# A change to a kernel

A Trainium2 kernel in Tile for eight cores. Each change is traced through the code before it is run; then its result is given, and at the end why.

## The reference

~~~python
import jax, jax.numpy as jnp
from jax import lax
import numpy as np
D_MODEL = 1024
BATCH = 1
SEQ = 1024
DEPTH = 1
CHUNK = 64
Q_BLOCK = 128
SB_HEADS = 8
SB_HEAD_DIM = 64
SB_WIDTH = SB_HEADS * SB_HEAD_DIM
HG_HEADS = 4
HG_HEAD_DIM = 128
HG_WIDTH = HG_HEADS * HG_HEAD_DIM
N_BRANCH = 2
D_FF = 4 * D_MODEL
IN_COLS = 3 * SB_WIDTH + 4 * HG_WIDTH + N_BRANCH * D_MODEL
EPS = 1e-6
kernel_name = "hybrid_stickbreak_hgrn2_gated_merge"
def rmsnorm(x, g):
    xf = x.astype(jnp.float32)
    y = xf * lax.rsqrt(jnp.mean(xf * xf, axis=-1, keepdims=True) + EPS)
    return y * g.astype(jnp.float32)
def split_heads(t, n_heads):
    b, s, w = t.shape
    return t.reshape(b, s, n_heads, w // n_heads).transpose(0, 2, 1, 3)
def merge_heads(t):
    b, h, s, d = t.shape
    return t.transpose(0, 2, 1, 3).reshape(b, s, h * d)
def stick_breaking_attention(q, k, v):
    b, h, s, dh = q.shape
    nb = s // Q_BLOCK
    scale = dh ** -0.5
    qb = q.reshape(b, h, nb, Q_BLOCK, dh).transpose(2, 0, 1, 3, 4)
    kpos = jnp.arange(s)
    def block(args):
        qi, i = args
        qpos = i * Q_BLOCK + jnp.arange(Q_BLOCK)
        z = jnp.einsum('bhqd,bhkd->bhqk', qi, k) * scale
        mask = kpos[None, :] < qpos[:, None]
        log_beta = jax.nn.log_sigmoid(z)
        log_rem = jnp.where(mask, log_beta - z, 0.0)
        between = lax.cumsum(log_rem, axis=3, reverse=True) - log_rem
        w = jnp.where(mask, jnp.exp(log_beta + between), 0.0)
        return jnp.einsum('bhqk,bhkd->bhqd', w, v)
    out = lax.map(block, (qb, jnp.arange(nb)))
    return out.transpose(1, 2, 0, 3, 4).reshape(b, h, s, dh)
def hgrn2_chunkwise(q, k, v, log_f):
    b, h, s, dk = q.shape
    dv = v.shape[-1]
    nc = s // CHUNK
    def to_chunks(t):
        return t.reshape(b, h, nc, CHUNK, t.shape[-1]).transpose(2, 0, 1, 3, 4)
    qc, kc, vc, gc = to_chunks(q), to_chunks(k), to_chunks(v), to_chunks(log_f)
    causal = jnp.arange(CHUNK)[:, None] >= jnp.arange(CHUNK)[None, :]
    def step(state, inp):
        qi, ki, vi, gi = inp
        bcum = jnp.cumsum(gi, axis=2)
        diff = bcum[:, :, :, None, :] - bcum[:, :, None, :, :]
        decay = jnp.exp(jnp.where(causal[:, :, None], diff, -jnp.inf))
        scores = jnp.einsum('bhtd,bhsd,bhtsd->bhts', qi, ki, decay)
        o = jnp.einsum('bhts,bhse->bhte', scores, vi) \
            + jnp.einsum('bhtd,bhde->bhte', qi * jnp.exp(bcum), state)
        b_last = bcum[:, :, -1:, :]
        k_dec = ki * jnp.exp(b_last - bcum)
        state = jnp.exp(b_last[:, :, 0, :])[..., None] * state \
            + jnp.einsum('bhsd,bhse->bhde', k_dec, vi)
        return state, o
    s0 = jnp.zeros((b, h, dk, dv), jnp.float32)
    _, o = lax.scan(step, s0, (qc, kc, vc, gc))
    return o.transpose(1, 2, 0, 3, 4).reshape(b, h, s, dv)
def hybrid_layer(x, layer, norm1_g, w_in, b_gate, lb_logits, hg_norm_g, w_o_sb, w_o_hg, w_out,
                 norm2_g, w_ff1, w_ff2):
    f32 = jnp.float32
    xn = rmsnorm(x, norm1_g[layer])
    u = xn @ w_in[layer].astype(f32)
    c = np.cumsum([SB_WIDTH, SB_WIDTH, SB_WIDTH, HG_WIDTH, HG_WIDTH, HG_WIDTH, HG_WIDTH, D_MODEL])
    q_sb, k_sb, v_sb, f_raw, i_hg, q_hg, g_hg, gate_sb, gate_hg = jnp.split(u, list(c), axis=-1)
    o_sb = stick_breaking_attention(split_heads(q_sb, SB_HEADS), split_heads(k_sb, SB_HEADS),
                                    split_heads(v_sb, SB_HEADS))
    o_sb = merge_heads(o_sb)
    lb_all = jnp.cumsum(jax.nn.softmax(lb_logits.astype(f32), axis=0), axis=0)
    lb = lb_all[layer]
    sig = jax.nn.sigmoid(f_raw)
    f = lb + (1.0 - lb) * sig
    log_f = jnp.log(f)
    k_hg = (1.0 - lb) * jax.nn.sigmoid(-f_raw)
    o_hg = hgrn2_chunkwise(split_heads(jax.nn.silu(q_hg), HG_HEADS), split_heads(k_hg, HG_HEADS),
                           split_heads(i_hg, HG_HEADS), split_heads(log_f, HG_HEADS))
    o_hg = rmsnorm(o_hg, hg_norm_g[layer].reshape(HG_HEADS, 1, HG_HEAD_DIM))
    o_hg = merge_heads(o_hg) * jax.nn.silu(g_hg)
    bg = b_gate[layer].astype(f32)
    g_a = jax.nn.sigmoid(gate_sb + bg[:D_MODEL])
    g_b = jax.nn.sigmoid(gate_hg + bg[D_MODEL:])
    merged = g_a * (o_sb @ w_o_sb[layer].astype(f32)) + g_b * (o_hg @ w_o_hg[layer].astype(f32))
    h = x.astype(f32) + merged @ w_out[layer].astype(f32)
    hn = rmsnorm(h, norm2_g[layer])
    a = jnp.square(jax.nn.relu(hn @ w_ff1[layer].astype(f32)))
    h = h + a @ w_ff2[layer].astype(f32)
    return h
def setup_float32(seed: int = 0) -> dict:
    key = jax.random.key(0)
    ks = jax.random.split(key, 14)
    f32 = jnp.float32
    def nrm(k, shape, fan_in):
        return jax.random.normal(k, shape, f32) * (fan_in ** -0.5)
    return {
        "x": jax.random.normal(ks[0], (BATCH, SEQ, D_MODEL), f32),
        "norm1_g": 1.0 + 0.05 * jax.random.normal(ks[1], (DEPTH, D_MODEL), f32),
        "w_in": nrm(ks[2], (DEPTH, D_MODEL, IN_COLS), D_MODEL),
        "b_gate": 0.05 * jax.random.normal(ks[3], (DEPTH, N_BRANCH * D_MODEL), f32),
        "lb_logits": 0.5 * jax.random.normal(ks[4], (DEPTH + 1, HG_WIDTH), f32),
        "hg_norm_g": 1.0 + 0.05 * jax.random.normal(ks[5], (DEPTH, HG_WIDTH), f32),
        "w_o_sb": nrm(ks[6], (DEPTH, SB_WIDTH, D_MODEL), SB_WIDTH),
        "w_o_hg": nrm(ks[7], (DEPTH, HG_WIDTH, D_MODEL), HG_WIDTH),
        "w_out": nrm(ks[8], (DEPTH, D_MODEL, D_MODEL), D_MODEL),
        "norm2_g": 1.0 + 0.05 * jax.random.normal(ks[9], (DEPTH, D_MODEL), f32),
        "w_ff1": nrm(ks[10], (DEPTH, D_MODEL, D_FF), D_MODEL),
        "w_ff2": nrm(ks[11], (DEPTH, D_FF, D_MODEL), D_FF),
        "final_g": 1.0 + 0.05 * jax.random.normal(ks[12], (D_MODEL,), f32),
    }
def reference_float32(x, norm1_g, w_in, b_gate, lb_logits, hg_norm_g, w_o_sb, w_o_hg, w_out,
              norm2_g, w_ff1, w_ff2, final_g):
    h = x.astype(jnp.float32)
    for layer in range(DEPTH):
        h = hybrid_layer(h, layer, norm1_g, w_in, b_gate, lb_logits, hg_norm_g, w_o_sb, w_o_hg,
                         w_out, norm2_g, w_ff1, w_ff2)
    return rmsnorm(h, final_g).astype(x.dtype)
_drawn_inputs = setup_float32
def setup_float32(seed=0):
    import zlib
    import numpy as np
    out = dict(_drawn_inputs(seed))
    spreads = {}
    factors = {'b_gate': 6.422, 'lb_logits': 2.921, 'hg_norm_g': 3.533}
    for name, (base, spread) in spreads.items():
        noise = np.random.default_rng([zlib.crc32(name.encode()), seed]).standard_normal(out[name].shape)
        drawn = base * np.exp(spread * noise) if base else spread * noise
        out[name] = __import__('jax').numpy.asarray(drawn.astype(out[name].dtype))
    for name, factor in factors.items():
        out[name] = (out[name] * factor).astype(out[name].dtype)
    return out
def setup_inputs():
    return {k: jnp.asarray(v).astype(jnp.bfloat16) for k, v in setup_float32(0).items()}
def reference(**inputs):
    out = reference_float32(**{k: v.astype(jnp.float32) for k, v in inputs.items()})
    return jax.tree.map(lambda v: v.astype(jnp.bfloat16), out)
~~~

## The kernel

This version passes the check below. Parts that the changes do not touch are left out, as marked.

~~~python
from concourse import mybir
import concourse.bass as bass
from concourse.libnrt import get_dma_mask_from_physical, logical_to_physical_core_id
from concourse.replica_groups import CoreAddress
from concourse.masks import make_identity, make_upper_triangular, make_lower_triangular
BF = mybir.dt.bfloat16
F = mybir.dt.float32
AF = mybir.ActivationFunctionType
ALU = mybir.AluOpType
EPS = 1e-6
GROUPS = [list(range(8))]
NEG = -30000.0
CLAMP = 80.0
NW1 = 17
NW2 = 18
PRE = 6
FA = 8
FB = 7
MID = 14
XA = 640
BIG = 1.0e30
def input_shard_spec():
    return {"x": (None, ("core_a", "core_b", "hbm"), None)}
class Buf:
    def __init__(self, cls, make):
        self.cls, self.make, self.tile, self.users = cls, make, None, 0
    def get(self):
        if self.tile is None:
            self.tile = self.make()
        return self.tile
class Plan:
    ENGS = ("PE", "ACT", "DVE", "POOL", "NET")
    LAT = {"PE": 0.2, "ACT": 0.14, "DVE": 0.12, "POOL": 0.15, "NET": 0.0}
    def __init__(self, caps):
        self.ops, self.writer, self.caps = [], {}, dict(caps)
    def op(self, eng, dur, fn, reads=(), writes=(), bufs=(), hold=()):
        deps = {self.writer[n] for n in list(reads) + list(writes) if n in self.writer}
        i = len(self.ops)
        engs = (eng,) if isinstance(eng, str) else eng
        durs = dur if isinstance(dur, tuple) else (dur,) * len(engs)
        self.ops.append(dict(engs=engs, durs=durs, fn=fn, deps=deps, bufs=list(bufs)))
        for b in list(bufs) + list(hold):
            b.users += 1
        for n in writes:
            self.writer[n] = i
        return i
    def emit(self, order):
        assert sorted(i for i, _ in order) == list(range(len(self.ops)))
        done = set()
        for i, e in order:
            o = self.ops[i]
            assert o["deps"] <= done and self.ENGS[e] in o["engs"]
            done.add(i)
            if o["fn"] is not None:
                o["fn"](self.ENGS[e])
def kernel(tc, ins, outs):
    nc = tc.nc
    out = outs[0]
    x = ins["x"]
    w_in = ins["w_in"][0]
    pid = nc.partition_id()
    half = pid % 2
    hp = (pid // 2) * 2
    hd = pid // 2
    def sync_dep(later, earlier):
        tc.add_manual_dep(later.ins, earlier.ins.name, mybir.DependencyInfo(mybir.DependencyClass.Sync, mybir.DependencyReason.DATA), reason="pace")
    def order_dep(later, earlier):
        tc.add_manual_dep(later.ins, earlier.ins.name, mybir.DependencyInfo(mybir.DependencyClass.NoSync, mybir.DependencyReason.DATA), reason="order")
    import contextlib
    es = contextlib.ExitStack()
    per = es.enter_context(tc.sbuf_pool(name="per", bufs=1))
    psum = es.enter_context(tc.psum_pool(name="psum", bufs=1))
    def mm_bank(dt=F, n=512):
        return psum.tile([128, n], dt, tag="mm", bufs=2, name="mmb")
    def z_bank():
        return psum.tile([128, 512], F, tag="z", bufs=4, name="zb")
    W1 = per.tile([128, 8, 4096], BF, tag="W1", name="W1")
    WOS = per.tile([128, 4, 1024], BF, tag="WOS", name="WOS")
    WOH = per.tile([128, 4, 1024], BF, tag="WOH", name="WOH")
    WOUT = per.tile([128, 8, 1024], BF, name="WOUT")
    ident = per.tile([128, 128], BF, name="ident")
    ones = per.tile([128, 128], BF, name="ones")
    prmT = per.tile([128, 40], F, name="prmT")
    xT = per.tile([128, 8, 128], BF, name="xT")
    gT_all = per.tile([128, 8, 2, 128], BF, name="gT_all")
    oR = per.tile([128, 2, 4, 128], BF, name="oR")
    epst = per.tile([128, 1], F, name="epst")
    ph1 = tc.sbuf_pool(name="ph1", bufs=1)
    p1 = ph1.__enter__()
    apool = tc.sbuf_pool(name="att", bufs=1)
    ap = apool.__enter__()
    earlyA = tc.sbuf_pool(name="earlyA", bufs=1, side="right")
    pa = earlyA.__enter__()
    xnT = pa.tile([128, 8, 8, 128], BF, name="xnT")
    orecv = per.tile([128, 2, 8, 128], BF, name="orecv")
    st_all = per.tile([128, 8, 128], BF, name="st_all")
    ccm = tc.collective(replica_groups=GROUPS, shared_outs=[xnT[:], gT_all[:], orecv[:], st_all[:]], sems=8)
    cc = ccm.__enter__()
    nc.scalar.preload_act_table_set("natural_log_exp_and_others")
    whi = pa.tile([128, 8, 128], BF, name="whi")
    wsb = pa.tile([128, 8, 192], BF, name="wsb")
    wg = pa.tile([128, 8, 256], BF, name="wg")
    prm = pa.tile([24, 128], BF, name="prm")
    prm2 = pa.tile([16, 128], BF, name="prm2")
    wh = [pa.tile([128, 8, 128], BF, name="wh%d" % n) for n in range(3)] + [whi]
    earlyX = tc.sbuf_pool(name="earlyX", bufs=1, side="right")
    px = earlyX.__enter__()
    xo = px.tile([128, 1024], BF, name="xo")
    nc.sync.dma_start(out=xo[:, 0:XA], in_=x[0][:, 0:XA])
    nc.scalar.dma_start(out=xo[:, XA:1024], in_=x[0][:, XA:1024])
    nc.scalar.dma_start(out=WOS[:, 0, 0:512], in_=ins["w_o_sb"][0][0:128, 0:512])
    nc.scalar.dma_start(out=prm[0:8, :], in_=ins["norm1_g"][0].rearrange("(a b) -> a b", b=128))
    nc.scalar.dma_start(out=prm[8:16, :], in_=ins["norm2_g"][0].rearrange("(a b) -> a b", b=128))
    wv3 = w_in.rearrange("(c p) f -> p c f", p=128)
    def load_wh(n):
        off = (1536, 2560, 3072, 2048)[n]
        return nc.sync.dma_start(out=wh[n][:], in_=wv3[:, :, bass.ds(hd * 128 + off, 128)])
    def load_sb(n):
        return nc.sync.dma_start(out=wsb[:, :, n * 64:(n + 1) * 64], in_=wv3[:, :, bass.ds(pid * 64 + n * 512, 64)])
    for n in range(3):
        load_sb(n)
    load_wh(0)
    nc.vector.memset(prm2[:], 0.0)
    nc.sync.dma_start(out=prm2[0:2, :], in_=ins["lb_logits"][:, bass.ds(hd * 128, 128)])
    nc.sync.dma_start(out=prm2[2:4, :], in_=ins["b_gate"][0, bass.ds(pid * 256, 256)].rearrange("(a b) -> a b", b=128))
    nc.sync.dma_start(out=prm2[4:5, :], in_=ins["hg_norm_g"][0:1, bass.ds(hd * 128, 128)])
    nc.vector.memset(ones[:], 1.0)
    make_identity(nc, ident[:])
    nc.gpsimd.dma_start(out=prm[16:24, :], in_=ins["final_g"].rearrange("(a b) -> a b", b=128))
    nc.vector.memset(epst[:], EPS)
    wb = z_bank()
    def warm(n, after=None):
        for _ in range(n):
            m_ = nc.tensor.matmul(wb[:, 0:128], lhsT=ones[:], rhs=ones[:], start=True, stop=True, skip_group_check=True)
            if after is not None:
                order_dep(m_, after)
        return m_
    w_ = warm(26)
    pp = mm_bank(BF, 1024)
    order_dep(nc.tensor.transpose(pp[:, 0:24], prm[:], ident[0:24, 0:24]), w_)
    nc.scalar.copy(prmT[:, 0:24], pp[:, 0:24])
    g1T = prmT[:, 0:8]
    g2T = prmT[:, 8:16]
    xnm = px.tile([128, 8, 128], BF, name="xnm")
    ss = p1.tile([128, 2], F, name="ss")
    xnv = xnm[:].rearrange("p c f -> p (c f)")
    nc.scalar.activation(xnv[:, 0:XA], xo[:, 0:XA], AF.Square, accum_out=ss[:, 0:1])
    nc.vector.tensor_tensor_reduce(xnv[:, XA:1024], xo[:, XA:1024], xo[:, XA:1024], 1.0 / 1024, EPS, ALU.mult, ALU.add, ss[:, 1:2])
    rs = p1.tile([128, 1], F, name="rs")
    nc.scalar.activation(rs[:], ss[:, 0:1], AF.Ln, scale=1.0 / 1024, bias=ss[:, 1:2])
    nc.scalar.activation(rs[:], rs[:], AF.Exp, scale=-0.5)
    xn = px.tile([128, 1024], BF, name="xn")
    pts = [psum.tile([128, 1024], BF, tag="z", bufs=4, name="pt") for _ in range(2)]
    for n, (a, b) in enumerate(((0, 2), (2, 8))):
        nc.vector.tensor_scalar(xn[:, a * 128:b * 128], xo[:, a * 128:b * 128], rs[:], None, op0=ALU.mult)
        for c in range(a, b):
            t_ = nc.tensor.transpose(pts[n][:, c * 128:(c + 1) * 128], xn[:, c * 128:(c + 1) * 128], ident[:])
    for q in range(4):
        cs = slice(q * 2, q * 2 + 2)
        ev = nc.vector.tensor_tensor(xnm[:, cs, :], pts[min(q, 1)][:].rearrange("p (c f) -> p c f", f=128)[:, cs, :],
                                g1T[:, cs].unsqueeze(2).to_broadcast([128, 2, 128]), op=ALU.mult)
        inc = cc.remote_dma_broadcast_einops(xnT[:, cs, :, :], xnm[:, cs, :], remote_sem=cc.sems[q], repeat="R p c f -> S p c R f")
    pt2 = mm_bank(BF, 1024)
    for c in range(8):
        m_ = nc.tensor.transpose(pt2[:, c * 128:(c + 1) * 128], xo[:, c * 128:(c + 1) * 128], ident[:])
        order_dep(m_, t_)
    nc.scalar.copy(xT[:].rearrange("p c f -> p (c f)"), pt2[:])
    w_ = warm(24, m_)
    loads = [load_wh(1), load_wh(3), load_wh(2)]
    sync_dep(loads[0], ev)
    loads.append(nc.sync.dma_start(out=wg[:], in_=wv3[:, :, bass.ds(pid * 256 + 3584, 256)]))
    lbd = p1.tile([128, 1], F, name="lbd")
    for q in range(4):
        cc.wait_inc(cc.sems[q], inc, acquire=[xnT[:, q * 2:q * 2 + 2, :, :]])
    earlyX.__exit__(None, None, None)
    earlyB = tc.sbuf_pool(name="earlyB", bufs=1, side="right", reuse_waits="tile")
    wp = earlyB.__enter__()
    ut = p1.tile([128, 128], BF, name="ut")
    make_upper_triangular(nc, ut[:], val=1.0, diag=False)
    negtri = p1.tile([128, 128], BF, name="negtri")
    make_lower_triangular(nc, negtri[:], val=-1.0, diag=True)
    negm = p1.tile([128, 128], BF, name="negm")
    make_lower_triangular(nc, negm[:], val=NEG, diag=True)
    negones = p1.tile([128, 128], BF, name="negones")
    nc.vector.memset(negones[:], -1.0)
    mb = p1.tile([128, 128], BF, name="mb")
    nc.gpsimd.memset(mb[:], 1.0)
    mb3 = mb[:].rearrange("p (n w) -> p n w", w=8)
    nc.gpsimd.affine_select(out=mb3, in_=mb3, pattern=[[-8, 16], [0, 8]], compare_op=ALU.is_ge, fill=0.0, base=0, channel_multiplier=1)
    nc.gpsimd.affine_select(out=mb3, in_=mb3, pattern=[[8, 16], [1, 8]], compare_op=ALU.is_ge, fill=0.0, base=0, channel_multiplier=-1)
    m8 = p1.tile([128, 128], BF, name="m8")
    nc.gpsimd.memset(m8[:], 0.0)
    m83 = m8[:].rearrange("p (n w) -> p n w", w=16)
    nc.gpsimd.memset(m83[:, :, 8:16], 1.0)
    nc.gpsimd.affine_select(out=m83, in_=m83, pattern=[[-16, 8], [0, 16]], compare_op=ALU.is_ge, fill=0.0, base=0, channel_multiplier=1)
    nc.gpsimd.affine_select(out=m83, in_=m83, pattern=[[16, 8], [0, 16]], compare_op=ALU.is_ge, fill=0.0, base=7, channel_multiplier=-1)
    par = p1.tile([128, 8], F, name="par")
    nc.gpsimd.memset(par[:], 0.0)
    nc.gpsimd.memset(par[:].rearrange("p (a b) -> p a b", b=2)[:, :, 1:2], 1.0)
    flO = p1.tile([128, 1], F, name="flO")
    nc.vector.tensor_copy(flO[:], par[:, bass.ds(pid, 1)])
    flE = p1.tile([128, 1], F, name="flE")
    nc.vector.tensor_scalar(flE[:], flO[:], -1.0, 1.0, op0=ALU.mult, op1=ALU.add)
    def load(dst, src, depth=4):
        d = nc.sync.dma_start(out=dst, in_=src)
        sync_dep(d, loads[-depth])
        loads.append(d)
    def stream(dst, src, piece):
        n = dst.shape[1]
        for a in range(0, n, piece):
            load(dst[:, a:a + piece, :], src[a * 128:(a + piece) * 128, :].rearrange("(a p) f -> p a f", p=128))
    load(WOS[:, 0, 512:1024], ins["w_o_sb"][0][0:128, 512:1024])
    stream(WOS[:, 1:4], ins["w_o_sb"][0][128:512], 1)
    stream(WOH, ins["w_o_hg"][0], 1)
    stream(WOUT, ins["w_out"][0], 1)
    def load_w1(i):
        a, hh = divmod(i, 4)
        load(W1[:, a, hh * 1024:(hh + 1) * 1024], ins["w_ff1"][0, a * 128:(a + 1) * 128, hh * 1024:(hh + 1) * 1024])
    for i in range(NW1):
        load_w1(i)
    xnf = xnT[:].rearrange("p c a f -> p c (a f)")
    QT = p1.tile([128, 1024], BF, name="QT")
    KT = p1.tile([128, 1024], BF, name="KT")
    order_dep(nc.vector.memset(KT[64:128, :], 0.0), ev)
    xo_off = bass.ds(half * 4, 4)
    osend = p1.tile([128, 2, 8, 128], BF, name="osend")
    order_dep(nc.vector.memset(osend[:, 0], 0.0), ev)
    incs, exps, last_pv = {}, [None], [None]
    Sz = [[p1.tile([128, 512], BF, name="Sx%d%d" % (g, j)) for j in range(2)] for g in range(2)]
# ... lines 230 to 232 left out
    gsend = p1.tile([128, 2, 8, 128], BF, name="gsend")
    vp = p1.tile([128, 8, 128], BF, name="vp")
    kT = p1.tile([128, 512], BF, name="kT")
    qT = p1.tile([128, 512], BF, name="qT")
    ggT = p1.tile([128, 512], BF, name="ggT")
    iv = p1.tile([128, 4, 128], BF, name="iv")
    Bx = p1.tile([128, 513], F, name="Bx")
    nc.gpsimd.memset(Bx[:, 0:1], 0.0)
    B = Bx[:, 1:513]
    sT = p1.tile([128, 4, 128], BF, name="sT")
    dec = p1.tile([128, 4], F, name="dec")
    S = p1.tile([128, 4, 128], F, name="S")
    Sb = p1.tile([128, 4, 128], BF, name="Sb")
    Sin = p1.tile([128, 128], BF, name="Sin")
    lb = p1.tile([128, 1], F, name="lb")
    omlb = p1.tile([128, 1], F, name="omlb")
    P = Plan({"mm": 2, "z": 4, "oT0": 1, "oT1": 1, "ze": 2, "sp": 4, "wt": 2, "D": 3, "E": 3, "xc": 2, "sg": 2,
              "ki": 1, "qi": 1, "qG": 1, "qb": 1, "S0": 2, "S1": 2, "X64": 1, "X32": 1, "X16": 1, "X8": 1})
    def new(cls):
# ... lines 252 to 257 left out
        if cls in ("oT0", "oT1"):
            return Buf(cls, lambda: psum.tile([128, 512], F, tag=cls, name=cls))
        if cls == "ze":
            return Buf(cls, lambda: ap.tile([128, 512], F, tag="ze", bufs=2, name="e"))
        if cls == "sp":
            return Buf(cls, lambda: ap.tile([128, 512], BF, tag="sp", bufs=4, name="sp"))
        if cls == "wt":
            return Buf(cls, lambda: ap.tile([128, 512], BF, tag="wt", bufs=2, name="wt"))
        if cls == "D":
            return Buf(cls, lambda: p1.tile([128, 512], F, tag="D", bufs=3, name="D"))
        if cls in ("xc", "sg"):
            return Buf(cls, lambda: wp.tile([128, 512], F, tag=cls, bufs=2, name=cls))
        if cls == "E":
            return Buf(cls, lambda: wp.tile([128, 512], BF, tag="E", bufs=3, name="E"))
        if cls in ("ki", "qi", "qG", "qb", "X64", "X32", "X16", "X8"):
            return Buf(cls, lambda: wp.tile([128, 512], BF, tag=cls, name=cls))
        return Buf(cls, lambda: None)
    MM = 0.263
# ... lines 276 to 279 left out
    DP = ("DVE", "POOL")
    def vg(e):
        return nc.gpsimd if e == "POOL" else nc.vector
    for nm, t_ in (("prm2", 8.8), ("xn0", 8.0), ("xn1", 9.45), ("xn2", 10.9), ("xn3", 12.35), ("whq", 14.4), ("whi", 15.9), ("whg", 17.4), ("wg", 18.9)):
        P.op("NET", t_, None, writes=[nm])
    def copy(e, out_, in_):
        return nc.scalar.copy(out_, in_) if e == "ACT" else nc.vector.tensor_copy(out_, in_)
    def v3(ap_):
        return ap_.rearrange("p (c f) -> p c f", f=128)
    bp = new("mmb")
    def par_tr(e):
        nc.tensor.transpose(bp.get()[:, 0:16], prm2[:], ident[0:16, 0:16])
    def par_copy(e):
        nc.vector.tensor_copy(prmT[:, 24:40], bp.get()[:, 0:16])
        nc.vector.tensor_tensor(lbd[:], prmT[:, 24:25], prmT[:, 25:26], op=ALU.subtract)
    def par_exp(e):
        for t_, sc_ in ((lb, -1.0), (omlb, 1.0)):
            nc.scalar.activation(t_[:], lbd[:], AF.Exp, scale=sc_)
    def par_rec(e):
        for t_ in (lb, omlb):
            nc.vector.tensor_scalar(t_[:], t_[:], 1.0, None, op0=ALU.add)
        for t_ in (lb, omlb):
            nc.vector.reciprocal(t_[:], t_[:])
# ... lines 303 to 306 left out
    def qk_mm(b, hh, cs):
        def fn(e):
            for c in cs:
                nc.tensor.matmul(b.get()[:], lhsT=wsb[:, c, 0:128], rhs=xnf[:, c, hh * 512:(hh + 1) * 512], start=(c == 0), stop=(c == 7))
        return fn
    def h_mm(b, n, cs):
        def fn(e):
            for c in cs:
                nc.tensor.matmul(b.get()[:], lhsT=wh[n][:, c, :], rhs=xnT[:, c, xo_off, :].rearrange("p a f -> p (a f)"), start=(c == 0), stop=(c == 7))
        return fn
    def chunks(mk, b, name, reads, extra):
        for q in range(4):
            P.op("PE", 2 * MM, mk(range(q * 2, q * 2 + 2)), reads=["xn%d" % q] + extra, writes=[name], bufs=[b])
# ... lines 320 to 327 left out
    def v_mm(cs):
        def fn(e):
            for c in cs:
                for tb in (7, 6, 5, 4, 3, 2, 1, 0):
                    nc.tensor.matmul(bv.get()[:, tb * 64:(tb + 1) * 64], lhsT=xnT[:, c, tb, :], rhs=wsb[:, c, 128:192], start=(tb == 7 and c == 0), stop=(c == 7), skip_group_check=True)
        return fn
# ... lines 334 to 340 left out
    def clamp(b, xc):
        return lambda e: nc.vector.tensor_scalar(xc.get()[:], b.get()[:], -CLAMP, None, op0=ALU.max)
    def actf(dst, src, f, **kw):
        def fn(e):
            return nc.scalar.activation(dst.get()[:], src.get()[:], f, **kw)
        return fn
# ... lines 347 to 358 left out
    def silu(n, bank, wname, outw, mul):
        b, x_, s_ = new(bank), new("xc"), new("sg")
        chunks(lambda cs: h_mm(b, n, cs), b, "p%d" % n, [], [wname])
        P.op("DVE", dvf(512), clamp(b, x_), reads=["p%d" % n], writes=["x%d" % n], bufs=[b, x_])
        P.op("ACT", act(512, 1), actf(s_, x_, AF.Exp, scale=-1.0), reads=["x%d" % n], writes=["e%d" % n], bufs=[x_, s_])
        P.op("ACT", act(512, 1), actf(s_, s_, AF.Ln, bias=1.0), reads=["e%d" % n], writes=["l%d" % n], bufs=[s_])
        P.op("ACT", act(512, 1), actf(s_, s_, AF.Exp, scale=-1.0), reads=["l%d" % n], writes=["s%d" % n], bufs=[s_])
        P.op("DVE", 0.66, lambda e: mul(x_.get(), s_.get()), reads=["s%d" % n, "prm"], writes=[outw], bufs=[x_, s_])
    silu(1, "oT1", "whq", "qT", lambda x_, s_: nc.vector.tensor_tensor(qT[:], x_[:], s_[:], op=ALU.mult))
    bi = new("mm")
    def i_mm(tb):
        def fn(e):
            for c in range(8):
                nc.tensor.matmul(bi.get()[:, tb * 128:(tb + 1) * 128], lhsT=xnT[:, c, bass.ds(half * 4 + tb, 1), :].rearrange("p a f -> p (a f)"), rhs=whi[:, c, :], start=(tb == 0 and c == 0), stop=(c == 7), skip_group_check=True)
        return fn
# ... lines 374 to 377 left out
    def dsub(eng, D, w, ref, name):
        def fn(e):
            Bv = B.rearrange("p (n w) -> p n w", w=w)
            r_ = (Bx[:, 0:512].rearrange("p (n w) -> p n w", w=w)[:, :, 0:1] if ref is None else Bv[:, :, ref:ref + 1]).to_broadcast([128, 512 // w, w])
            return (nc.gpsimd if e == "POOL" else nc.vector).tensor_tensor(D.get()[:].rearrange("p (n w) -> p n w", w=w), Bv, r_, op=ALU.subtract)
        P.op(eng, (1.0 if eng == "POOL" else 0.6) if isinstance(eng, str) else tuple(1.0 if x_ == "POOL" else 0.6 for x_ in eng), fn, reads=["B"], writes=[name], bufs=[D])
    def expmul(src, sname, val, vname, dst, name, scale=1.0):
        E = new("E")
        bufs = [src] if src is not None else []
        P.op("ACT", act(512, 1), lambda e: nc.scalar.activation(E.get()[:], src.get()[:] if src is not None else B, AF.Exp, scale=scale), reads=[sname], writes=[name + "E"], bufs=bufs + [E])
        P.op(DP, (dvb(512), pol(512)), lambda e: vg(e).tensor_tensor(dst.get()[:], E.get()[:], val[:], op=ALU.mult), reads=[name + "E", vname], writes=[name], bufs=[E, dst])
# ... lines 389 to 395 left out
    def tr(e):
        for c in range(4):
            nc.tensor.transpose(bk.get()[:, c * 128:(c + 1) * 128], ki.get()[:, c * 128:(c + 1) * 128], ident[:])
    P.op("PE", 0.27, tr, reads=["ki"], writes=["kdp"], bufs=[bk, ki])
    P.op(("ACT", "DVE"), (0.48, 0.6), lambda e: copy(e, E_kd.get()[:], bk.get()[:, 0:512]), reads=["kdp"], writes=["kd"], bufs=[bk, E_kd])
    def kv(e):
        for c in range(4):
            nc.tensor.matmul(bkv.get()[:, c * 128:(c + 1) * 128], lhsT=E_kd.get()[:, c * 128:(c + 1) * 128], rhs=iv[:, c, :], start=(c == 0), stop=True, skip_group_check=True)
    P.op("PE", 0.27, kv, reads=["kd", "iv"], writes=["kv"], bufs=[E_kd, bkv])
    def states(e):
        nc.vector.tensor_copy(S[:, 0, :], bkv.get()[:, 0:128])
        for c in range(1, 4):
            nc.vector.scalar_tensor_tensor(S[:, c, :], S[:, c - 1, :], dec[:, c:c + 1], bkv.get()[:, c * 128:(c + 1) * 128], op0=ALU.mult, op1=ALU.add)
    P.op("DVE", 1.37, states, reads=["kv", "dec"], writes=["S"], bufs=[bkv])
    P.op(DP, (0.34, 1.0), lambda e: vg(e).tensor_copy(Sb[:], S[:]), reads=["S"], writes=["Sb"])
    def st_send(e):
        inc = cc.remote_dma_broadcast_einops(st_all[:], Sb[:, 3, :], remote_sem=cc.sems[4], repeat="R p f -> S p R f")
        cc.wait_inc(cc.sems[4], inc, acquire=[st_all[:]])
# ... lines 414 to 417 left out
    for h in (64, 32, 16, 8):
        w = 2 * h
        D, E, X = new("D"), new("E"), new("X%d" % h)
        Xs[h] = X
        dsub(("DVE", "POOL"), D, w, h - 1, "D%d" % h)
        def lexp(e, D=D, E=E, h=h, w=w):
            Dv = D.get()[:].rearrange("p (n w) -> p n w", w=w)
            Ew = E.get()[:].rearrange("p (n w) -> p n w", w=w)
            nc.scalar.activation(Ew[:, :, 0:h], Dv[:, :, 0:h], AF.Exp, scale=-1.0)
            nc.scalar.activation(Ew[:, :, h:w], Dv[:, :, h:w], AF.Exp)
        def lmul(e, E=E, X=X, h=h, w=w, k=0):
            Xv = X.get()[:].rearrange("p (n w) -> p n w", w=w)
            Ev = E.get()[:].rearrange("p (n w) -> p n w", w=w)
            sl, src = ((slice(0, h), kT), (slice(h, w), qT))[k]
            vg(e).tensor_tensor(Xv[:, :, sl], Ev[:, :, sl], src[:].rearrange("p (n w) -> p n w", w=w)[:, :, sl], op=ALU.mult)
# ... lines 433 to 440 left out
    def score(b, l, r):
        def fn(e):
            for c in range(4):
                cs = slice(c * 128, (c + 1) * 128)
                nc.tensor.matmul(b.get()[:, cs], lhsT=l.get()[:, cs], rhs=r.get()[:, cs], start=(c == 0), stop=True, skip_group_check=True)
        return fn
# ... lines 447 to 457 left out
        def lcopy(e, pl=pl, h=h):
            plv = v3(pl.get()[:])
            for j in range(64 // h):
                s0 = j * 2 * h
                nc.vector.tensor_copy(sT[s0:s0 + h, :, s0 + h:s0 + 2 * h], plv[s0:s0 + h, :, s0 + h:s0 + 2 * h])
# ... lines 463 to 467 left out
    def hout(e):
        for c in range(4):
            cs = slice(c * 128, (c + 1) * 128)
            nc.tensor.matmul(po.get()[:, cs], lhsT=iv[:, c, :], rhs=sT[:, c, :], start=(c == 0), stop=False, skip_group_check=True)
            if c > 0:
                nc.tensor.matmul(po.get()[:, cs], lhsT=Sb[:, c - 1, :], rhs=qi.get()[:, cs], start=False, stop=False, skip_group_check=True)
        nc.tensor.matmul(po.get()[:], lhsT=Sin[:], rhs=qG.get()[:], start=False, stop=True, skip_group_check=True)
# ... lines 475 to 480 left out
    def oh_mul(e):
        incs["oh"] = nc.vector.tensor_tensor(osend[:, 0, bass.ds(half * 4, 4), :], v3(po.get()[:]), v3(og.get()[:]), op=ALU.mult)
    P.op("DVE", 0.65, oh_mul, reads=["og"], writes=["oh"], bufs=[og, po])
    def o_send(n):
        def fn(e):
            incs["o"] = cc.remote_dma_broadcast_einops(orecv[:, n], osend[:, n], remote_sem=cc.sems[6 + n], rearrange="R p S f -> S p R f")
        return fn
# ... lines 488 to 504 left out
        def softplus(e, z=z, e_=e_, sp=sp, r=r, lo=lo, diag=diag):
            nc.vector.scalar_tensor_tensor(sp.get()[:, r], e_.get()[:, r], 80.0, z.get()[:, r], op0=ALU.min, op1=ALU.max)
            if diag:
                nc.vector.tensor_tensor(sp.get()[:, lo:lo + 128], sp.get()[:, lo:lo + 128], ut[:], op=ALU.mult)
        P.op("DVE", dvf(n) + (0.26 if diag else 0), softplus, reads=[u_ + "l"], writes=[u_ + "sp"], bufs=[z, e_, sp])
        def tri(e, z=z, sp=sp, r=r, lo=lo, diag=diag, first=first):
            nc.tensor.matmul(z.get()[:, r], lhsT=negtri[:], rhs=sp.get()[:, r], start=False, stop=False, skip_group_check=True)
            if diag:
                nc.tensor.matmul(z.get()[:, lo:lo + 128], lhsT=ident[:], rhs=negm[:], start=False, stop=first, skip_group_check=True)
# ... lines 514 to 521 left out
        def wexp(e, z=z, wt=wt, r=r):
            exps[0] = nc.scalar.activation(wt.get()[:, r], z.get()[:, r], AF.Exp)
# ... lines 524 to 529 left out
        def pv(e, i=i, g=g, wt=wt, r=r, first=first):
            last_pv[0] = nc.tensor.matmul(oT[g].get()[:, r], lhsT=vp[:, i, :], rhs=wt.get()[:, r], start=first, stop=(i == 0), skip_group_check=True)
# ... lines 532 to 537 left out
                def g_mm(e, b=b, n=n, hh=hh, q=q):
                    for c in range(q * 2, q * 2 + 2):
                        nc.tensor.matmul(b.get()[:], lhsT=wg[:, c, n * 128:(n + 1) * 128], rhs=xnf[:, c, hh * 512:(hh + 1) * 512], start=(c == 0), stop=(c == 7))
                P.op("PE", 2 * MM, g_mm, reads=["wg", "xn3"], writes=["gt%d%d" % (n, hh)], bufs=[b])
            def g_ev(e, b=b, n=n, hh=hh):
                if e == "ACT":
                    nc.scalar.activation(gsend[:, n, hh * 4:hh * 4 + 4, :], v3(b.get()[:]), AF.Identity, bias=prmT[:, 26 + n:27 + n])
                else:
                    nc.vector.tensor_scalar(gsend[:, n, hh * 4:hh * 4 + 4, :], v3(b.get()[:]), prmT[:, 26 + n:27 + n], None, op0=ALU.add)
            P.op(("ACT", "DVE"), (0.57, 0.66), g_ev, reads=["gt%d%d" % (n, hh), "prm"], writes=["gs%d%d" % (n, hh)], bufs=[b])
    def g_send(e):
        incs["g"] = cc.remote_dma_broadcast_einops(gT_all[:], gsend[:], remote_sem=cc.sems[5], rearrange="R p n S f -> S p R n f")
# ... lines 550 to 587 left out
    W2a = pw.tile([128, 16, 1024], BF, name="W2a")
# ... lines 589 to 601 left out
    W2b = p2.tile([128, 16, 1024], BF, name="W2b")
# ... lines 603 to 613 left out
    mT = p2.tile([128, 8, 128], BF, name="mT")
    last_wo = [None]
    def wo(W, n, jj, b, other=None):
# ... lines 617 to 620 left out
        t = p2.tile([128, 4, 128], BF, tag="mt%d" % n, bufs=2, name="t")
# ... lines 622 to 640 left out
    hT = p2.tile([128, 8, 128], F, name="hT")
    hg = p2.tile([128, 8, 128], BF, name="hg")
# ... lines 643 to 656 left out
    aT = p2.tile([128, 32, 128], BF, name="aT")
    def ff1(m4, b, ks):
        for j in range(4):
            for k in ks:
                col = (m4 * 4 + j) * 128
                nc.tensor.matmul(b[:, j * 128:(j + 1) * 128], lhsT=W1[:, k, col:col + 128], rhs=hg[:, k, :], start=(j == 0 and k == 0), stop=(k == 7), skip_group_check=True)
# ... lines 663 to 667 left out
    s4 = p2.tile([128, 4, 128], F, tag="rl", bufs=2, name="s4")
# ... lines 669 to 673 left out
    rb = p2.tile([128, 1, 128], F, name="rb")
    nc.scalar.activation(rb[:, 0, :], bst[:, 0:128], AF.Ln, scale=1.0 / 1024, bias=epst[:])
    nc.scalar.activation(rb[:], rb[:], AF.Exp, scale=-0.5)
    for m4 in range(8):
# ... lines 678 to 680 left out
        r = p2.tile([128, 4, 128], F, tag="rl", bufs=2, name="r")
        nc.vector.scalar_tensor_tensor(r[:], fb[m4][:].rearrange("p (c f) -> p c f", f=128), 0.0, rb[:].to_broadcast([128, 4, 128]), op0=ALU.max, op1=ALU.mult)
        nc.scalar.activation(aT[:, m4 * 4:m4 * 4 + 4, :], r[:], AF.Square)
    NT = (80, 48)
    fin = per.tile([80, 2, 8, 1024], BF, tag="W1", name="fin")
# ... lines 686 to 688 left out
    RNG = ((1, 5, 8), (1, 4, 6, 8))
# ... lines 690 to 706 left out
    BLK = (range(0, 6), range(6, 8))
# ... lines 708 to 710 left out
    def ff2(hf, jj, ks):
        nt = NT[hf]
        for k in ks:
            for j, m in enumerate(BLK[jj]):
                nc.tensor.matmul(bbs[hf][jj][:, j * nt:(j + 1) * nt], lhsT=(W2a if k < 16 else W2b)[:, k % 16, m * 128:(m + 1) * 128], rhs=aT[:, k, hf * 80:hf * 80 + nt],
                                 start=(j == 0 and k == 0 and jj == 0), stop=(k == 31), skip_group_check=True)
    for hf, ks in ((0, range(16)), (1, range(PRE))):
        nc.tensor.matmul(bbs[hf][1][:, 0:2 * NT[hf]].rearrange("p (c f) -> p c f", f=NT[hf]), lhsT=ident[:], rhs=h67[:, :, hf * 80:hf * 80 + NT[hf]], start=True, stop=False, skip_group_check=True)
        for jj in range(2):
            ff2(hf, jj, ks)
    ff2(0, 0, range(16, 32))
    ybs = [p2.tile([128, 8, 80], BF, tag="yb", bufs=2, name="yb") for _ in range(2)]
    t0s = [p2.tile([80, 1024], BF, tag="t0", bufs=2, name="t0") for _ in range(2)]
    sqd = orecv[:, 1].rearrange("p a f -> p (a f)")
    dg = p2.tile([128, 8, 128], BF, name="dg")
    for m in range(8):
        nc.gpsimd.tensor_scalar(dg[:, m], ident[:], prmT[:, 16 + m:17 + m], None, op0=ALU.mult)
    def add_h(hf, jj):
        nt, blk = NT[hf], BLK[jj]
        js = slice(blk[0], blk[-1] + 1)
        return nc.vector.tensor_tensor(ybs[hf][:, js, 0:nt], bbs[hf][jj][:, 0:len(blk) * nt].rearrange("p (c f) -> p c f", f=nt), hT[:, js, hf * 80:hf * 80 + nt], op=ALU.add)
    def squares(hf, jj, sq):
        nt, blk = NT[hf], BLK[jj]
        js = slice(blk[0], blk[-1] + 1)
        if jj:
            zv = bbs[hf][1][:, 0:2 * nt].rearrange("p (c f) -> p c f", f=nt)
            nc.scalar.activation(sq[:, js, 0:nt], zv, AF.Square)
            return nc.vector.tensor_copy(ybs[hf][:, js, 0:nt], zv)
        nc.scalar.activation(sq[:, js, 0:nt], ybs[hf][:, js, 0:nt], AF.Square)
    def turn(hf, jj):
        nt, pts = NT[hf], {}
        for m in BLK[jj]:
            if m in (0, 4):
                pts[m] = psum.tile([128, 512], F, tag="oT%d" % (m // 4), name="pt")
            elif m == 6:
                pts[m] = mm_bank()
            o = 0 if m < 4 else 4 if m < 6 else 6
            nc.tensor.matmul(pts[o][0:nt, (m - o) * 128:(m - o + 1) * 128], lhsT=ybs[hf][:, m, 0:nt], rhs=dg[:, m], start=(m == o), stop=True, skip_group_check=True)
        return pts
    def rows(hf, pts):
        for m, pt in pts.items():
            n = 512 if m == 0 else 256
            copy("DVE" if m else "ACT", t0s[hf][0:NT[hf], m * 128:m * 128 + n], pt[0:NT[hf], 0:n])
    sq = orecv[:, 0]
    for hf in range(2):
        nt, t0 = NT[hf], t0s[hf]
        if hf:
            ff2(1, 0, range(MID + FB, 32))
        add_h(hf, 0)
        squares(hf, 0, sq)
        s3 = sqd[:, 0:3 * nt].rearrange("p (a f) -> p a f", f=nt)
        nc.gpsimd.tensor_tensor(s3, sq[:, 0:3, 0:nt], sq[:, 3:6, 0:nt], op=ALU.add)
        if hf:
            ff2(1, 1, range(PRE, 26))
        else:
            ff2(1, 0, range(PRE, PRE + FA))
        pts = turn(hf, 0)
        if hf:
            ff2(1, 1, range(26, 32))
        else:
            ff2(1, 0, range(PRE + FA, MID))
            ff2(0, 1, range(16, 32))
        rows(hf, pts)
        squares(hf, 1, sq)
        if not hf:
            ff2(1, 0, range(MID, MID + FB))
        bss = mm_bank()[0:nt, 0:1]
        for i, l_ in enumerate((s3[:, 0], s3[:, 1], s3[:, 2], sq[:, 6, 0:nt], sq[:, 7, 0:nt])):
            nc.tensor.matmul(bss, lhsT=l_, rhs=ones[:, 0:1], start=(i == 0), stop=(i == 4))
        pts = turn(hf, 1)
        ry = p2.tile([80, 1], F, tag="ry", bufs=2, name="ry")
# ... lines 782 to 789 left out
~~~

## The check

Each version is built for the chip and then run in the instruction-level simulator with its race detector on. The run must end, and the outputs must be finite and agree with the reference within bounds. A version can fail by a data race, a semaphore race, a deadlock, NaN or inf, wrong values, a read of memory that it has not written, or a refusal by the build. The simulator fills memory that was never written with NaN and refuses most reads of bytes that still belong to an earlier tile. Tile gives a tile its slot at its first write; tiles of one tag take their slots in the order in which the code first writes them, while other ready work may be reordered; a deadlock over slots is found when the kernel is built.

## Change 1, to the kernel above

~~~diff
--- before.py
+++ after.py
@@ -13,10 +13,10 @@
 CLAMP = 80.0
 NW1 = 17
 NW2 = 18
-PRE = 6
+PRE = 5
 FA = 8
 FB = 7
-MID = 14
+MID = 13
 XA = 640
 BIG = 1.0e30
 def input_shard_spec():
~~~

### Trace

1. The diff has one hunk with two constants. `PRE` goes 6 to 5 and `MID` goes 14 to 13. `FA = 8` and `FB = 7` stay. The printed uses are all k ranges of `ff2`: `range(PRE)`, `range(PRE, PRE + FA)`, `range(PRE + FA, MID)`, `range(MID, MID + FB)`, `range(MID + FB, 32)` and `range(PRE, 26)`. The touched memory is the PSUM of `bbs[1][0]` and `bbs[1][1]`, read against `W2a`, `W2b` and `aT`. No tag, shape or semaphore is altered in the printed lines.

2. Coverage for hf=1, jj=0. The preamble gives `range(5)`: k 0..4. In the hf=0 pass `ff2(1, 0, range(PRE, PRE + FA))` gives 5..12. `range(PRE + FA, MID)` is range(13, 13), which is empty. `range(MID, MID + FB)` gives 13..19. In the hf=1 pass `range(MID + FB, 32)` gives 20..31. The union is 0..31, each once. Before the change it was 0..5, 6..13, range(14, 14), 14..20, 21..31. The middle call was already empty, so an empty range is not new.

3. Coverage for hf=1, jj=1. The preamble gives 0..4, `range(PRE, 26)` gives 5..25, and `range(26, 32)` gives 26..31. Each k occurs once. For hf=0 the ranges use `range(16)` and `range(16, 32)`, which do not depend on the constants.

4. Does the start flag still fall on the right matmul? `start=(j == 0 and k == 0 and jj == 0)` needs k=0 for jj=0, and it comes in the preamble's `range(5)`, j=0. That clears the whole bank's bits for the quadrants written; the other five column blocks, j=1..5 of 48 columns, then overwrite on clear bits. The first_mm rule over the 2 KiB bank in the Trainium skill's PSUM page supports this. For jj=1 the start is the identity matmul on `h67`, which precedes both `ff2` calls in the preamble. Both starts keep their places.

5. Does the stop flag come last? `stop=(k == 31)` for jj=0 is in `range(20, 32)`, before `add_h(1, 0)`. For jj=1 it is in `range(26, 32)`, before `squares(1, 1, sq)`. Neither is moved ahead of a reader.

6. Are the operands written by then? `W2a if k < 16 else W2b` with `k % 16`: the group 13..19 reads W2a 13..15 and W2b 0..3, where formerly 14..20 read W2a 14, 15 and W2b 0..4. The hf=0 call `ff2(0, 0, range(16, 32))` has already read all of W2b for blocks 0..5 before the loop, and `ff2(0, 0, range(16))` all of W2a. Block m 6..7 of W2b is read in `ff2(0, 1, range(16, 32))` first, and jj=1 of hf=1 reads it later. `aT` is written for all 32 by the `m4` loop in code before `ff2` begins. Each read follows its writer in the code, and Tile tracks it.

7. Does the PE order meet a slot cycle? The k=5 matmuls leave the preamble and join the group after `squares(0, 0, sq)`, before `turn(0, 0)`. k=13 moves from that group to the one after `squares(0, 1, sq)`, and k=20 to the hf=1 head. `turn` takes tags "oT0", "oT1" and "mm"; `bss` takes "mm". These first writes keep their sequence, and the accumulators `bbs[1]` were first written in the preamble in both versions and stay live until hf=1's readers. No tile's first write or last reader moves across another.

8. Could a bank conflict arise between hf=1 matmuls and hf=0 readers? The allocation of `bbs` is left out. If hf=0 and hf=1 shared a bank, same-tensor serialization would apply, and the groups would have interleaved before the change as well: `add_h(0, 0)` reads after the preamble wrote both. The number of open groups is unchanged, and the hf=1 start stays before the moved matmuls. This closes without the unseen lines.

9. Are the constants used in left-out lines? Lines 686 to 688, 690 to 706, 708 to 710 and 782 to 789 are left out and may mention `PRE` or `MID`; no printed line shows such a use. In particular the consumers of the sums, `rows` and `squares`, do not use them.

10. Is the sum altered in value? The k order per output column stays ascending, 0..31, so the fp32 accumulation order within each column is identical. Only the interleaving between banks changes.

11. Weighing: no printed line yields a fault. The riskiest new placement is the k=13..19 group of hf=1 beginning at 13, closed by `range(PRE, PRE + FA)` ending at 12 and `range(MID + FB, 32)` beginning at 20. The forecast is a pass, with timing the only difference expected.

Verdict before the run: it passes the check (chance of passing: 96 in 100).

### Result

The version passed the check.

## Why change 1 passed

A near version gave wrong values:

~~~text
AssertionError: relative error 5.669869e-02 > 2e-2
assert 0.056698685744692855 < 0.02
~~~

From that version to this one:

~~~diff
--- before.py
+++ after.py
@@ -14,5 +14,5 @@
 NW1 = 17
 NW2 = 18
-PRE = 6
+PRE = 5
 FA = 8
 FB = 7
~~~

The change could most easily have broken the contraction over k for `hf=1`, `jj=0`, which is cut into five `ff2` calls. It stays right because `PRE + FA` equals `MID`: 5 + 8 = 13 here, 6 + 8 = 14 in the first kernel. The pieces are 0..4, 5..12, an empty `range(PRE + FA, MID)`, 13..19 and 20..31, so each k is added once. For `jj=1` the pieces 0..4, 5..25 and 26..31 also meet.

The near version differs only by `PRE = 6` with `MID = 13`. There `range(PRE, PRE + FA)` ends at 13 and `range(14, 13)` is empty, but `range(MID, MID + FB)` begins at 13 again. Block k=13 is accumulated twice into `bbs[1][0]`, for output blocks 0..5 and the 48 tokens of the second group. No access is illegal and nothing races, so the message is the finite `relative error 5.669869e-02 > 2e-2`. `jj=1` is unharmed there: 0..5, 6..25, 26..31.

The deciding rule comes from the code: the bounds must not decrease, because with `MID` below `PRE + FA` the call `range(PRE + FA, MID)` is empty and the next piece repeats blocks already added. The Trainium skill's PSUM page supplies why a repeat adds: a matmul without `first_mm` accumulates where the bit is set. A chip run of either version is not run; the doubled term would likely be the same there.

The trace in hindsight. The forecast was right. Step 2 decided it, by counting 0..31 once each, and step 3 did the same for `jj=1`. Step 7 is false in "The k=5 matmuls leave the preamble and join the group after `squares(0, 0, sq)`": this holds for `jj=0` only; for `jj=1`, k=5 goes to `ff2(1, 1, range(PRE, 26))` in the `hf=1` pass. Its conclusion about slots is unaffected. Step 8 rested on the left-out allocation of `bbs` although it says "This closes without the unseen lines"; the shared bank is only a supposition there. Step 9 rested on left-out lines too, and it is wrong to name `rows` as a consumer of the sums: `rows` reads the tiles that `turn` wrote, while `add_h` and `squares` read `bbs`. The pass settles, for the simulator, the doubts about unprinted uses of the two constants and about bank sharing.

To carry over. When a constant that bounds split accumulation ranges changes, recount every piece per output group for gaps and repeats; here, with `FA = 8` kept, `MID` could go to 13 only with `PRE` lowered as well, so that `PRE + FA` did not exceed `MID`; `PRE = 5` with `MID = 14` would also have covered each k once.
